# A change to a kernel

A Trainium2 kernel in Tile. Each change is traced through the code before it is run; then its result is given, and at the end why.

## The inputs

From the reference program:

~~~python
D_MODEL = 1024
BATCH = 1
SEQ = 2048
DEPTH = 1
CTX_LEN = 256
GRID_W = 64
EXPAND = 2
D_MIX = EXPAND * D_MODEL
D_S5 = D_MIX // 2
D_LRU = D_MIX - D_S5
S5_GROUP = 16
S5_GROUPS = D_S5 // S5_GROUP
S5_STATE = 64
LRU_HEADS = 16
LRU_HEAD_DIM = D_LRU // LRU_HEADS
LRU_C = 8.0
CONV_W = 4
CONV_PAD = (1, 2)
N_DIR = 2
EPS = 1e-6
kernel_name = "hybrid_s5_rglru_prefix_block"
~~~

The reference program's inputs, by name, type and shape:

~~~text
x: float32 [1, 2048, 1024]
c: float32 [1, 1024]
ctx: float32 [1, 256, 1024]
c_ctx: float32 [1024]
w_mod: float32 [1, 1024, 3072]
b_mod: float32 [1, 3072]
norm_g: float32 [1, 1024]
w_in: float32 [1, 1024, 4096]
s5_a_re: float32 [1, 2, 64, 64]
s5_a_im: float32 [1, 2, 64, 64]
s5_log_step: float32 [1, 2, 64]
s5_b_re: float32 [1, 2, 64, 64, 16]
s5_b_im: float32 [1, 2, 64, 64, 16]
s5_c_re: float32 [1, 2, 64, 16, 64]
s5_c_im: float32 [1, 2, 64, 16, 64]
s5_d: float32 [1, 1024]
s5_w_glu: float32 [1, 1024, 1024]
s5_b_glu: float32 [1, 1024]
lru_conv_w: float32 [1, 4, 1024]
lru_conv_b: float32 [1, 1024]
lru_w_a: float32 [1, 2, 16, 64, 64]
lru_b_a: float32 [1, 2, 1024]
lru_w_x: float32 [1, 2, 16, 64, 64]
lru_b_x: float32 [1, 2, 1024]
lru_lam: float32 [1, 2, 1024]
w_out: float32 [1, 2048, 1024]
final_g: float32 [1024]
~~~

## The kernel

This version passes the check below. Parts that the changes do not touch are left out, as marked.

~~~python
import math
from contextlib import ExitStack
from itertools import chain, islice
import concourse.bass as bass
import concourse.tile as tile
from concourse import mybir
from concourse.masks import make_identity
F32 = mybir.dt.float32
F32R = mybir.dt.float32r
AF = mybir.ActivationFunctionType
ALU = mybir.AluOpType
PSUM = bass.MemoryType.PSUM
DRAM = bass.MemoryType.DRAM
P = 128
D = 1024
KT = 8
L = 2048
LC = 256
ROWS = 32
EPS = 1e-6
G = 64
NCH = 144
T = 16
TWO_PI = 2.0 * math.pi
def merge(main, *sides):
    acc = [0.0] * len(sides)
    for _ in main:
        for i, (gen, rate) in enumerate(sides):
            acc[i] += rate
            while acc[i] >= 1.0:
                acc[i] -= 1.0
                next(gen, None)
def drain(gen):
    if gen is not None:
        for _ in gen:
            pass
class Block:
    def __init__(self, tc, ios):
        self.tc, self.nc = tc, tc.nc
        self.io = ios
    def constants(self, cp):
        nc, io = self.nc, self.io
        self.ident = cp.tile([P, P], F32, name="ident")
        make_identity(nc, self.ident)
        self.eps = cp.tile([P, 1], F32, name="eps")
        nc.vector.memset(self.eps, EPS)
        self.col = {}
    def columns(self, cp, tmp, rows, eng, silu=False):
        nc = self.nc
        n = sum(k for _, k in rows)
        st = tmp.tile([P, P], F32, tag="vst", bufs=2, name="vst")
        off = 0
# ... lines 53 to 57 left out
        ps = self.psT.tile([P, 512], F32, tag="t", name="psv")
# ... lines 59 to 61 left out
        off = 0
# ... lines 63 to 75 left out
    def lam_consts(self, cp, tmp):
# ... lines 77 to 79 left out
        ab, z, s, s2, acc, mx = (t(n) for n in ("lab", "lz", "ls", "ls2", "lacc", "lmx"))
# ... lines 81 to 85 left out
        v.reciprocal(out=s, in_=s)
# ... lines 87 to 92 left out
        v.tensor_mul(out=acc, in0=acc, in1=s)
        v.scalar_tensor_tensor(out=acc, in0=acc, scalar=2.0, in1=mx, op0=ALU.mult, op1=ALU.add)
        self.c8h = cp.tile([P, 16], F32, name="c8h")
        self.nc8 = cp.tile([P, 16], F32, name="nc8")
        v.tensor_scalar(out=self.c8h, in0=acc, scalar1=4.0, scalar2=None, op0=ALU.mult)
        v.tensor_scalar(out=self.nc8, in0=acc, scalar1=-8.0, scalar2=None, op0=ALU.mult)
    def adaln(self, cp, tmp):
        nc, v = self.nc, self.nc.vector
        wm = self.io["w_mod"].rearrange("o (k p) n -> p (o k) n", p=P)
        sc = self.cond = cp.tile([P, KT, 2], F32, name="cond")
        v.tensor_copy(out=sc[:, :, 0], in_=self.col["c"])
        v.tensor_copy(out=sc[:, :, 1], in_=self.col["c_ctx"])
# ... lines 105 to 107 left out
        for ch in range(9):
            row = None
            if ch < 8:
                w = tmp.tile([P, KT, 256], F32, tag="wmod", bufs=3, name="wmod")
                nc.sync.dma_start(out=w, in_=wm[:, :, ch * 256:(ch + 1) * 256])
                ps = self.psM.tile([P, 512], F32, tag="mm", name="psm")
                for k in range(KT):
                    nc.tensor.matmul(ps[0:2, :256], lhsT=sc[:, k, :], rhs=w[:, k, :], start=(k == 0), stop=(k == KT - 1))
                row = tmp.tile([2, 256], F32, tag="modrow", bufs=2, name="modrow")
                v.tensor_copy(out=row, in_=ps[0:2, :256])
            if prev is not None:
                for i in range(2):
                    nc.tensor.transpose(pm[:, 2 * ch - 2 + i, :], prev[:, i * P:(i + 1) * P], self.ident[0:2, 0:2])
            prev = row
            yield
        self.ga = cp.tile([P, 2, KT], F32, name="ga")
        self.sh = cp.tile([P, 2, KT], F32, name="sh")
        bm = self.col["b_mod"]
        for s in range(2):
            v.tensor_add(out=self.sh[:, s, :], in0=pm[:, 0:8, s], in1=bm[:, 0:8])
# ... lines 128 to 142 stand in the diff
                v.tensor_scalar(out=acc, in0=w, scalar1=c, scalar2=None, op0=ALU.mult)
            else:
                v.scalar_tensor_tensor(out=acc, in0=w, scalar=c, in1=acc, op0=ALU.mult, op1=ALU.add)
            yield
        for n in range(2):
# ... lines 148 to 155 stand in the diff
        xs = []
        rs = tmp.tile([P, 4], F32, tag="rs", bufs=3, name="rs")
        for i, src in enumerate(srcs):
            x = tmp.tile([P, D], F32, tag="xrow", bufs=10 if not act else 4, name="xrow")
            src(x)
            sq = tmp.tile([P, D], mybir.dt.bfloat16, tag="xf", bufs=2, name="sq")
            nc.scalar.activation(out=sq, in_=x, func=AF.Square, accum_out=rs[:, i:i + 1])
            xs.append(x)
        nc.scalar.activation(out=rs[:, :n], in_=rs[:, :n], func=AF.Sqrt, scale=1.0 / D, bias=self.eps)
        v.reciprocal(out=rs[:, :n], in_=rs[:, :n])
        for i, x in enumerate(xs):
            if act:
                nc.scalar.activation(out=x, in_=x, func=AF.Copy, scale=rs[:, i:i + 1])
            else:
                v.tensor_scalar(out=x, in0=x, scalar1=rs[:, i:i + 1], scalar2=None, op0=ALU.mult)
        yield
        w = n * P
        hi, lo = new()
        for k in range(KT):
# ... lines 175 to 177 left out
            xf = tmp.tile([P, 512], F32, tag="xf", bufs=2, name="xf")
            nc.scalar.activation(out=xf[:, :w], in_=ps[:, :w], func=AF.Identity, bias=self.sh[:, s, k:k + 1],
                                 scale=self.ga[:, s, k:k + 1])
            if act:
                nc.scalar.copy(out=hi[:, k, :w], in_=xf[:, :w])
            else:
                v.tensor_copy(out=hi[:, k, :w], in_=xf[:, :w])
            v.tensor_sub(out=lo[:, k, :w], in0=xf[:, :w], in1=hi[:, k, :w])
            if k % 4 == 3:
                yield
    def xrows(self, q, i):
        def load(t):
            xv = self.io["x"].rearrange("o (r c) d -> c (o r) d", c=64)
            self.nc.sync.dma_start(out=t, in_=xv[16 * q + 4 * i:16 * q + 4 * i + 4])
        return load
    def ctxrows(self, i):
        def load(t):
            self.nc.sync.dma_start(out=t, in_=self.io["ctx"][0, i * P:(i + 1) * P, :])
        return load
    def wload(self, src):
        raw = self.wp.tile([P, KT, P], F32, tag="wraw", bufs=2, name="wraw")
        self.nc.sync.dma_start(out=raw, in_=src)
        return raw
    def wsplit(self, raw, copy):
        lo = self.wp.tile([P, KT, P], F32R, tag="wlo", bufs=2, name="wlo")
        hi = self.wp.tile([P, KT, P], F32R, tag="whi", bufs=2, name="whi")
        copy(out=hi, in_=raw)
        self.nc.vector.tensor_sub(out=lo, in0=raw, in1=hi)
        return hi, lo
    def mm3(self, ps, whi, wlo, xhi, xlo, ks=range(KT)):
        nc = self.nc
        for k in ks:
            nc.tensor.matmul(ps, lhsT=whi(k), rhs=xhi(k), start=(k == 0), stop=False)
            nc.tensor.matmul(ps, lhsT=whi(k), rhs=xlo(k), start=False, stop=False)
            nc.tensor.matmul(ps, lhsT=wlo(k), rhs=xhi(k), start=False, stop=(k == KT - 1))
    def projections(self, half, kinds):
        nc = self.nc
        win = self.io["w_in"].rearrange("o (k p) n -> p (o k) n", p=P)
        base = {"u_s5": 0, "g_s5": D, "u_lru": 2 * D, "g_lru": 3 * D}
        def load(i):
            if i < len(blocks):
# ... lines 219 to 225 stand in the diff
            if group == ("g_s5",) and half:
                blocks += [("g_s5", b, [t]) for t in both for b in range(8)]
            else:
                blocks += [(kind, b, ["c"] + both if half == 0 and kind[0] == "u" else both)
                           for b in range(8) for kind in group]
        if half == 0:
            kind, n = kinds[0][0], int(2)
            blocks[:n] = [(kind, b, ["c", 0]) for b in range(n)] + [(kind, b, [1]) for b in range(n)]
        raw = load(0)
        w = split(raw, blocks[0][0])
        raw = load(1)
        for i, (kind, b, tiles) in enumerate(blocks):
# ... lines 238 to 245 stand in the diff
                ps = self.psM.tile([P, 512], F32, tag="mm", name="pp")
                for ks in (range(4), range(4, KT)):
                    self.mm3(ps[:, :n], lambda k: whi[:, k, :], lambda k: wlo[:, k, :],
                             lambda k: xh[:, k, :n], lambda k: xl[:, k, :n], ks)
                    if ks[0] == 0:
                        yield
                if kind in ("u_lru", "g_lru"):
                    o = self.stp.tile([P, 512], F32, tag="st2", bufs=2, name="ust")
                    if kind == "u_lru":
                        nc.scalar.copy(out=o[:, :n], in_=ps[:, :n])
                        pos = 0 if tl == "c" else LC + tl * 512
                        nc.scalar.dma_start(out=self.U[r, pos:pos + n], in_=o[:, :n])
                    else:
                        if half:
                            nc.scalar.activation(out=o, in_=ps, func=AF.Sigmoid)
                            nc.vector.tensor_mul(out=o, in0=ps, in1=o)
                        else:
                            nc.scalar.activation(out=o, in_=ps, func=AF.Silu)
# ... lines 264 to 272 stand in the diff
                    nc.scalar.activation(out=o.rearrange("p (j a r) -> p a j r", j=8, a=2),
                                         in_=ps.rearrange("p (a j r) -> p a j r", a=2, j=8), func=AF.Silu)
                    nc.scalar.dma_start(out=self.GS[tl, r].rearrange("d j c -> d (j c)"), in_=o)
                if tl == tiles[0] and i + 1 < len(blocks):
                    w = split(raw, blocks[i + 1][0])
# ... lines 278 to 297 stand in the diff
        tl_x = [(X0 + i * 512, 512) for i in range(4)]
# ... lines 299 to 316 stand in the diff
                v.scalar_tensor_tensor(out=xc, in0=ut[:, k:k + N], scalar=cw[:, k * 8 + b:k * 8 + b + 1],
                                       in1=xc, op0=ALU.mult, op1=ALU.add)
            return xc
        def gates(b, d, gw, xc, rr, gi):
            bias = [self.col[n][:, d * 8 + b:d * 8 + b + 1] for n in ("lru_b_a", "lru_b_x")]
            for o, n in [(0, X0)] + (tl_x if d == 0 else tl_x[::-1]):
                for w, dst in ((0, rr), (1, gi)):
                    pool, tag = ((self.psG, "g"), (self.psT, "t"))[w]
                    ps = pool.tile([P, 512], F32, tag=tag, name="pg")
                    nc.tensor.matmul(ps[:, :n], lhsT=gw[:, d, w, :], rhs=xc[:, o:o + n], start=True, stop=True)
                    nc.scalar.activation(out=dst[:, o:o + n], in_=ps[:, :n], func=AF.Sigmoid, bias=bias[w])
                yield
        def finish(b, aa, gi, tt):
            for d in range(2):
                v.scalar_tensor_tensor(out=tt[d], in0=aa[d], scalar=1.0, in1=tt[d], op0=ALU.add, op1=ALU.mult)
                v.tensor_mul(out=gi[d], in0=gi[d], in1=tt[d])
                yield
                f = (lambda t, s: t[:, s]) if d == 0 else (lambda t, s: t[:, s][:, ::-1])
                init = tt[d][:, LC - 1:LC] if d == 0 else tt[d][:, 0:1]
                v.tensor_tensor_scan(out=f(tt[d], c_), data0=f(aa[d], c_), data1=f(gi[d], c_), initial=0.0,
                                     op0=ALU.mult, op1=ALU.add)
                v.tensor_tensor_scan(out=f(tt[d], x_), data0=f(aa[d], x_), data1=f(gi[d], x_), initial=init,
                                     op0=ALU.mult, op1=ALU.add)
# ... lines 340 to 360 stand in the diff
                gi.append(big("gi", 3))
                for i, _ in enumerate(gates(b, d, gw, xc, rr[d], gi[d])):
                    if i % 2 == 0:
# ... lines 364 to 383 stand in the diff
        for _ in prev:
            yield
    def s5_params(self, sp, tmp):
        nc, v = self.nc, self.nc.vector
        S, B3 = [P, G], [P, G, T]
        tt = lambda n: tmp.tile(S, F32, tag="prm_" + n, bufs=1, name="prm_" + n)
        raw = {}
        for nm in ("s5_a_re", "s5_a_im"):
            st = tmp.tile([G, 2, 64], F32, tag="prm_st", bufs=2, name="prm_st")
            nc.sync.dma_start(out=st, in_=self.io[nm][0].rearrange("d g n -> g d n"))
            ps = self.psT.tile([P, 512], F32, tag="t", name="psp")
            nc.tensor.transpose(ps[:, :G], st.rearrange("g d n -> g (d n)"), self.ident[:G, :G])
            raw[nm] = tt(nm)
            v.tensor_copy(out=raw[nm], in_=ps[:, :G])
        step = tt("step")
        for d in range(2):
            nc.sync.dma_start(out=step[d * 64:(d + 1) * 64, :],
                              in_=self.io["s5_log_step"][0, d:d + 1, :].to_broadcast([64, G]))
        yield
        ar, ai = raw["s5_a_re"], raw["s5_a_im"]
        nc.scalar.activation(out=step, in_=step, func=AF.Exp)
        mag, th, k, sn, cs, t1 = tt("mag"), tt("th"), tt("k"), tt("sn"), tt("cs"), tt("t1")
        v.tensor_mul(out=mag, in0=ar, in1=step)
        nc.scalar.activation(out=mag, in_=mag, func=AF.Exp)
        v.tensor_mul(out=th, in0=ai, in1=step)
        MAGIC = 12582912.0
        v.tensor_scalar(out=k, in0=th, scalar1=1.0 / TWO_PI, scalar2=MAGIC, op0=ALU.mult, op1=ALU.add)
# ... lines 411 to 415 left out
        for c in (c1, c2, c3):
            v.scalar_tensor_tensor(out=th, in0=k, scalar=-c, in1=th, op0=ALU.mult, op1=ALU.add)
# ... lines 418 to 458 left out
        v.reciprocal(out=den, in_=den)
# ... lines 460 to 478 left out
        for nm, q, sign in (("s5_c_re", 0, 1.0), ("s5_c_im", 1, -1.0)):
            tv = self.CE[:, q].rearrange("p (a b) h -> p a (b h)", b=8)
            for half in range(2):
                st = self.stp.tile([P, 512], F32, tag="st2", bufs=2, name="cst").rearrange(
                    "p (a d n) -> p a d n", a=4, d=2)
                for d in range(2):
                    src = self.io[nm][0, d, half * 32:(half + 1) * 32].rearrange("(a b) h n -> (b h) a n", b=8)
# ... lines 486 to 506 left out
    def s5_tables(self, tp):
        nc, v = self.nc, self.nc.vector
        def product(o, sh, pR, pI, x, xsw):
            t = tp.tile(sh, F32, tag="ot", bufs=1, name="ot")
# ... lines 511 to 555 left out
        def store(gq, pk):
            kk = self.stp.tile([P, 512], F32, tag="st2", bufs=2, name="kk")
            nc.scalar.copy(out=kk[:, 0:240], in_=pk[1][:, 0:240])
            nc.scalar.copy(out=kk[:, 256:496], in_=pk[0][:, 16:256])
            k0 = kk[:, 240:256]
            v.scalar_tensor_tensor(out=k0, in0=self.dmask, scalar=self.dcol[:, gq:gq + 1], in1=pk[0][:, 0:16],
                                   op0=ALU.mult, op1=ALU.add)
            v.tensor_add(out=k0, in0=k0, in1=pk[1][:, 240:256])
            for q, n in ((0, 1), (1, 2), (3, 1)):
                r = 32 * q + q % 2 * 16
                nc.gpsimd.dma_start(out=self.KD[4 * gq + q:4 * gq + q + n].rearrange("g h l k -> (g h) (l k)"),
                                    in_=kk[r:r + 16 * n, 0:496])
        made, quads, done = {}, {}, None
        for gp in range(G // 2 + 4):
# ... lines 570 to 584 left out
    def s5_skip(self, cp, tmp):
        nc, v = self.nc, self.nc.vector
        st = tmp.tile([16, 4, 2, T], F32, name="dst")
        for e in range(2):
            nc.sync.dma_start(out=st[:, :, e], in_=self.flat("s5_d").rearrange("(a b h) -> a b h", b=4, h=T))
        ps = self.psT.tile([P, 512], F32, tag="t", name="psd")
# ... lines 591 to 596 left out
    def s5_inputs(self, gp, zt, hb):
        nc = self.nc
        for gl in range(32):
            g = hb * 32 + gl
            gi = gl % 2
# ... lines 602 to 608 left out
            ps = self.psM.tile([P, 512], F32, tag="mm", name="pw")
# ... lines 610 to 617 left out
            src = pw[:, :, 16:].rearrange("p c (q r) -> p c q r", q=4)
# ... lines 619 to 622 left out
    def load_u(self, gp, g):
        u = gp.tile([P, 2, 4, NCH], F32, tag="u", bufs=2, name="u")
        for kt in range(2):
            src = self.ZU[kt, g * 16:(g + 4) * 16].rearrange("(g h) j c -> (h j) g c", g=4)
            self.nc.sync.dma_start(out=u[:, kt], in_=src)
        return u
    def s5_scan(self, sp, zt, hb):
# ... lines 630 to 633 left out
        for s in range(NCH):
            cur, nxt = zt[:, :, :, s], zt[:, :, :, s + 1]
# ... lines 636 to 640 left out
    def s5_outputs(self, gp, go, zt, hb):
        nc = self.nc
        for gl in range(32):
            g = hb * 32 + gl
            gi = gl % 2
# ... lines 646 to 648 left out
            if gi == 0:
                e = gp.tile([P, 2, 2, T, T], F32, tag="t2", bufs=2, name="et")
                src = self.ED[g // 4].rearrange("p (c a) -> p c a", c=2)[:, :, g % 4 * 256:g % 4 * 256 + 512]
                nc.sync.dma_start(out=e.rearrange("p c g j h -> p c (g j h)"), in_=src)
                ps = self.psM.tile([P, 512], F32, tag="mm", name="py")
# ... lines 654 to 656 left out
            src = bass.AP(tensor=kd.tensor, offset=kd.offset, ap=[[31 * T, 16], [T, 8], [1, 24 * T]])
# ... lines 658 to 662 left out
            nc.scalar.copy(out=hv[64:128], in_=z[64:128][:, :, ::-1].rearrange("p c (r q) -> p c q r", q=4))
            for a in range(2):
                o = py[:, gi, a, :]
                ms = lambda t: t[:, a * 8:(a + 1) * 8, :].rearrange("p j h -> p (j h)")
                for i in range(2):
                    nc.tensor.matmul(o, lhsT=ms(m[:, i * 8:i * 8 + T]), rhs=u[:, i, 16:], start=(i == 0), stop=False)
                for i in range(2):
                    nc.tensor.matmul(o, lhsT=ms(e[:, i, gi]), rhs=h[:, i, :], start=False, stop=(i == 1))
            if gi == 1:
                y = self.stp.tile([P, 512], F32, tag="st2", bufs=2, name="y").rearrange("p (a n) -> p a n", a=4)
# ... lines 673 to 677 left out
    def whalf(self, pool, src, tag, out, n, gate=False, rp=None):
        nc = self.nc
        cs = slice(n * 512, (n + 1) * 512)
        w = pool.tile([P, 2, KT, 512], F32R, tag=tag, bufs=1, name=tag)
        hi, lo = w[:, 0], w[:, 1]
        out.append((hi, lo))
        def load(k):
            raw = (rp or self.stp).tile([P, 512], F32, tag="st2", bufs=2, name="wfraw")
            nc.sync.dma_start(out=raw, in_=src[k * P:(k + 1) * P, cs])
            return raw
        nxt = load(0)
        yield
        for k in range(KT):
            raw = nxt
            if k + 1 < KT:
                nxt = load(k + 1)
            if gate:
                nc.vector.tensor_mul(out=raw, in0=raw, in1=self.gt[:, cs])
            nc.scalar.copy(out=hi[:, k, :], in_=raw)
            nc.vector.tensor_sub(out=lo[:, k, :], in0=raw, in1=hi[:, k, :])
# ... lines 698 to 742 stand in the diff
                self.mm3(ps, lambda k: hi[:, k, :], lambda k: lo[:, k, :],
# ... lines 744 to 750 stand in the diff
        bg = self.col["s5_b_glu"]
        ZD = self.ZD.rearrange("(b p) j a c -> p b (j a c)", p=P)
        N = 256
        def load(jp):
            y = op.tile([P, KT, N], F32, tag="y3", bufs=3, name="y3")
            src = self.YT[:, :, jp].rearrange("(b g) h a c -> (g h) b (a c)", b=8)
            nc.sync.dma_start(out=y, in_=src)
            return y
        ys = {0: self.split(op, load(0))}
        raw = {1: load(1)}
        yield
        order = [(jp, c) for c in range(2) for jp in range(2)] + [(jp, c) for jp in range(2, 8) for c in range(2)]
        def store(jp, c):
            cs = slice(c * 4, c * 4 + 4)
            nc.scalar.dma_start(out=ZD[:, cs, jp * N:(jp + 1) * N], in_=ys[jp][0][:, cs, :])
        for i, (jp, c) in enumerate(order):
            y, yh, yl = ys[jp]
            ghi, glo = wg[c]
            for bl in range(4):
                b = c * 4 + bl
                if bl % 2 == 0:
                    gs = op.tile([P, 2, 4, 2, 32], F32, tag="gs", bufs=2, name="gs")
                    for e in range(2):
                        src = self.GS[:, (b + e) * P:(b + e + 1) * P, jp * 2:jp * 2 + 2, :]
                        nc.sync.dma_start(out=gs[:, e].rearrange("p q j c -> p q (j c)"),
                                          in_=src.rearrange("q p j c -> p q (j c)"))
                ps = self.psM.tile([P, 512], F32, tag="mm", name="pgl")
                bs = slice(bl * P, (bl + 1) * P)
                self.mm3(ps[:, :N], lambda k: ghi[:, k, bs], lambda k: glo[:, k, bs],
                         lambda k: yh[:, k, :], lambda k: yl[:, k, :])
                if bl == 3 and c == 1 and jp + 2 < 8:
                    raw[jp + 2] = load(jp + 2)
                sg = op.tile([P, N], F32, tag="sg", bufs=2, name="sg")
                nc.scalar.activation(out=sg, in_=ps[:, :N], func=AF.Sigmoid, bias=bg[:, b:b + 1])
# ... lines 785 to 787 left out
                if bl == 1 and i > 0:
                    store(*order[i - 1])
                if bl == 2 and i + 1 < len(order) and order[i + 1][0] not in ys:
                    ys[order[i + 1][0]] = self.split(op, raw[order[i + 1][0]])
                yield
        store(*order[-1])
    def split(self, op, y):
        yh = op.tile([P, KT, 256], F32R, tag="yh", bufs=2, name="yh")
        yl = op.tile([P, KT, 256], F32R, tag="yl", bufs=2, name="yl")
        for h in range(2):
            hs = slice(h * 4, h * 4 + 4)
            self.nc.scalar.copy(out=yh[:, hs], in_=y[:, hs])
            self.nc.vector.tensor_sub(out=yl[:, hs], in0=y[:, hs], in1=yh[:, hs])
        return y, yh, yl
    def tail(self, op, hp, ws):
        nc, v = self.nc, self.nc.vector
        fg = hp.tile([P, D], F32, name="fg")
        nc.sync.dma_start(out=fg, in_=self.flat("final_g").unsqueeze(0).to_broadcast([P, D]))
        out = self.io["out"].rearrange("o t d -> (o t) d")
        ZD = self.ZD.rearrange("(b p) j a c -> p b (j a c)", p=P)
        def load(jp):
            y = op.tile([P, KT, 256], F32, tag="y3", bufs=3, name="y3")
# ... lines 810 to 842 stand in the diff
        with ExitStack() as es:
            pool = lambda st, name, side="left", **k: st.enter_context(
                tc.tile_pool(name=name, bufs=k.pop("bufs", 1), **({} if "space" in k else {"side": side}), **k))
            dp = pool(es, "dram", space=DRAM)
            dt = lambda n, s: dp.tile(s, F32, name=n)
            self.U = dt("U", [D, LC + L])
            self.GL = dt("GL", [D, L])
            self.YL = dt("YL", [D, L])
            self.ZU = dt("ZU", [2, D, 8, NCH])
# ... lines 852 to 857 stand in the diff
            self.KD = dt("KD", [G, T, 31, T])
            self.psM = pool(es, "psM", bufs=4, space=PSUM)
            self.psG = pool(es, "psG", bufs=2, space=PSUM)
            self.psT = pool(es, "psT", bufs=2, space=PSUM)
            self.cp = cp = pool(es, "cp")
            eW = ExitStack()
            with ExitStack() as eP:
                self.wp = pool(eP, "wp", "right")
                self.stp = pool(eP, "stp", "right")
                self.xh = {}
                def new(pl, q):
                    def make():
                        n = LC if q == "c" else 512
                        t = pl().tile([P, 2, KT, n], F32R, tag=f"x{q}", bufs=1, name=f"x{q}")
# ... lines 872 to 875 left out
                with ExitStack() as eA, ExitStack() as eS:
                    xa = pool(eA, "xa")
                    sp = pool(eS, "sp", "right")
                    with ExitStack() as eX:
                        tx = pool(eX, "tx", "right")
                        x1 = {}
                        gens = [self.xhat(tx, new(lambda: xa, "c"), [self.ctxrows(i) for i in range(2)], 1, False),
                                self.xhat(tx, new(lambda: xa, 0), xrows(0), 0, False),
                                self.xhat(tx, new(lambda: x1["p"], 1), xrows(1), 0, False)]
                        with ExitStack() as eT, ExitStack() as eU:
                            tm = pool(eT, "tm")
                            tu = pool(eU, "tu", "right")
# ... lines 888 to 892 left out
                            for _ in range(9):
# ... lines 894 to 897 left out
                            drain(ad)
# ... lines 899 to 901 left out
                        drain(gens[0])
                        next(gens[1])
                        next(gens[2])
                        drain(gens[1])
                        drain(gens[2])
                        self.lam_consts(cp, tx)
                    def prepare():
                        self.spb = pool(eS, "spb", "right")
                        yield from par
                        with ExitStack() as eT:
                            yield from self.s5_tables(pool(eT, "tp", "right"))
                        eS.close()
                        self.xb = pool(eP, "xb", "right")
                        with ExitStack() as eT:
# ... lines 916 to 937 stand in the diff
                outs = [self.s5_outputs(gp, go, zts[h], h) for h in range(2)]
                wl, wg, ws = [], [], []
# ... lines 940 to 961 stand in the diff
                glu = self.glu(og, wg)
                next(glu)
                drain(side)
            wgp = pool(eW, "wgp", "right")
            wsp = pool(es, "wsp")
            drain(self.whalf(wgp, self.io["s5_w_glu"][0], "wg", wg, 1, rp=wsp))
            load = chain(*(self.whalf(wsp, wout[:D], f"ws{n}", ws, n, True, wsp) for n in range(2)))
            merge(glu, [load, 0.3])
            drain(load)
            eW.close()
            drain(self.tail(og, pool(es, "hp", "right"), ws))
_INS = ["x", "c", "ctx", "c_ctx", "w_mod", "b_mod", "norm_g", "w_in", "s5_a_re", "s5_a_im", "s5_log_step",
        "s5_b_re", "s5_b_im", "s5_c_re", "s5_c_im", "s5_d", "s5_w_glu", "s5_b_glu", "lru_conv_w", "lru_conv_b",
        "lru_w_a", "lru_b_a", "lru_w_x", "lru_b_x", "lru_lam", "w_out", "final_g"]
_OUTS = [((1, 2048, 1024), "float32")]
def kernel(**inputs):
# ... lines 978 to 980 left out
    from concourse import mybir as _mybir
    from concourse.bass_utils import run_bass_kernel_spmd as _run
    nc = _bacc.Bacc("TRN2", target_bir_lowering=False, num_devices=1)
    arrays, ios = {}, {}
    for name in _INS:
        a = _np.ascontiguousarray(inputs[name])
        arrays[f"in_{name}_dram"] = a
        ios[name] = nc.dram_tensor(f"in_{name}_dram", a.shape, _mybir.dt.from_np(a.dtype), kind="ExternalInput").ap()
    shape, dtype = _OUTS[0]
    ios["out"] = nc.dram_tensor("out_0_dram", shape, _mybir.dt.from_np(_np.dtype(dtype)), kind="ExternalOutput").ap()
# ... lines 991 to 994 left out
~~~

## The check

Each version is built for the chip and then run in the instruction-level simulator with its race detector on. The run must end, and the outputs must be finite and agree with the reference within bounds. A version can fail by a data race, a semaphore race, a deadlock, NaN or inf, wrong values, a read of memory that it has not written, or a refusal by the build. The simulator fills memory that was never written with NaN and refuses most reads of bytes that still belong to an earlier tile. Tile gives a tile its slot at its first write; tiles of one tag take their slots in the order in which the code first writes them, while other ready work may be reordered; a deadlock over slots is found when the kernel is built.

## Change 1, to the kernel above

~~~diff
--- before.py
+++ after.py
@@ -128,15 +128,14 @@
             v.tensor_add(out=self.ga[:, s, :], in0=pm[:, 8:16, s], in1=bm[:, 8:16])
             v.scalar_tensor_tensor(out=self.ga[:, s, :], in0=self.ga[:, s, :], scalar=1.0,
                                    in1=self.col["norm_g"], op0=ALU.add, op1=ALU.mult)
-    def gate_row(self, pool, tmp):
+    def gate_row(self, tmp):
         nc, v = self.nc, self.nc.vector
-        self.gt = pool.tile([P, D], F32, name="gt")
-        ones = tmp.tile([P, P], F32, name="ones")
-        acc = self.stp.tile([P, T, 80], F32, tag="st4", bufs=2, name="gacc").rearrange("p a b -> p (a b)")[:, :D]
+        gt, acc = (tmp.tile([P, D], F32, tag="xrow", bufs=4, name=n) for n in ("gt", "gacc"))
+        ones = tmp.tile([P, P], F32, tag="xf", bufs=2, name="ones")
         v.memset(ones, 1.0)
-        nc.sync.dma_start(out=self.gt, in_=self.io["b_mod"][0:1, 2 * D:3 * D].to_broadcast([P, D]))
+        nc.sync.dma_start(out=gt, in_=self.io["b_mod"][0:1, 2 * D:3 * D].to_broadcast([P, D]))
         for k in range(KT):
-            w = self.wp.tile([P, D], F32, tag="wraw", bufs=2, name="wgt")
+            w = tmp.tile([P, D], F32, tag="xrow", bufs=4, name="wgt")
             nc.sync.dma_start(out=w, in_=self.io["w_mod"][0, k * P:(k + 1) * P, 2 * D:3 * D])
             c = self.cond[:, k, 0:1]
             if k == 0:
@@ -148,8 +147,9 @@
             sl = slice(n * 512, (n + 1) * 512)
             ps = self.psT.tile([P, 512], F32, tag="t", name="psg")
             nc.tensor.matmul(ps, lhsT=ones, rhs=acc[:, sl], start=True, stop=True)
-            v.tensor_add(out=self.gt[:, sl], in0=ps, in1=self.gt[:, sl])
-            yield
+            v.tensor_add(out=gt[:, sl], in0=ps, in1=gt[:, sl])
+            yield
+        nc.scalar.dma_start(out=self.GT, in_=gt[0:1, :])
     def xhat(self, tmp, new, srcs, s, act):
         nc, v = self.nc, self.nc.vector
         n = len(srcs)
@@ -219,7 +219,8 @@
                 cs = base[blocks[i][0]] + blocks[i][1] * P
                 return self.wload(win[:, :, cs:cs + P])
         def split(raw, kind):
-            return self.wsplit(raw, nc.vector.tensor_copy if half and kind != "g_s5" else nc.scalar.copy)
+            with self.tc.high_priority(offset=250):
+                return self.wsplit(raw, nc.vector.tensor_copy if half and kind != "g_s5" else nc.scalar.copy)
         both = [2 * half, 2 * half + 1]
         blocks = []
         for group in kinds:
@@ -238,8 +239,7 @@
             whi, wlo = w
             r = slice(b * P, (b + 1) * P)
             if kind == "u_s5":
-                off = 16 if half == 0 else 0
-                st = self.stp.tile([P, T, 64 + off], F32, tag="st4", bufs=2, name="zst")
+                st = self.stp.tile([P, T, 64], F32, tag="st4", bufs=1, name="zst")
             for tl in tiles:
                 n = 256 if tl == "c" else 512
                 xh, xl = self.xh[tl]
@@ -264,9 +264,12 @@
                         nc.scalar.dma_start(out=self.GL[r, tl * 512:tl * 512 + 512], in_=o)
                 elif kind == "u_s5":
                     if tl == "c":
-                        nc.scalar.copy(out=st[:, ::-1, 0:16], in_=ps[:, :256].rearrange("p (c j) -> p j c", j=T))
+                        sc = self.stp.tile([P, T, 16], F32, tag="st2", bufs=2, name="zsc")
+                        nc.scalar.copy(out=sc[:, ::-1, :], in_=ps[:, :256].rearrange("p (c j) -> p j c", j=T))
+                        for kt in range(2):
+                            nc.sync.dma_start(out=self.ZU[kt, r, :, 0:16], in_=sc[:, kt * 8:kt * 8 + 8, :])
                     else:
-                        o = off + (tl % 2) * 32
+                        o = (tl % 2) * 32
                         nc.scalar.copy(out=st[:, ::-1, o:o + 32], in_=ps.rearrange("p (j r) -> p j r", j=T))
                 else:
                     o = self.stp.tile([P, 512], F32, tag="st2", bufs=2, name="gst")
@@ -278,20 +281,10 @@
                     raw = load(i + 2)
                 yield
             if kind == "u_s5":
-                cs = slice(80, NCH) if half else slice(0, 80)
+                cs = slice(80, NCH) if half else slice(16, 80)
                 for kt in range(2):
                     nc.sync.dma_start(out=self.ZU[kt, r, :, cs], in_=st[:, kt * 8:kt * 8 + 8, :])
-    def lru_weights(self, lp, b):
-        nc = self.nc
-        gw = lp.tile([P, 2, 2, P], F32, tag="gw", bufs=2, name="gw")
-        nc.gpsimd.memset(gw[0:64, :, :, 64:128], 0.0)
-        nc.gpsimd.memset(gw[64:128, :, :, 0:64], 0.0)
-        for w, name in enumerate(("lru_w_a", "lru_w_x")):
-            for e in range(2):
-                src = self.io[name][0, :, 2 * b + e].rearrange("d i j -> i d j")
-                nc.sync.dma_start(out=gw[e * 64:(e + 1) * 64, :, w, e * 64:(e + 1) * 64], in_=src)
-        return gw
-    def lru(self, lp):
+    def lru(self, lp, le):
         nc, v = self.nc, self.nc.vector
         X0 = LC + 3
         N = X0 + L
@@ -299,18 +292,27 @@
         cw, cb = self.col["lru_conv_w"], self.col["lru_conv_b"]
         c_, x_ = slice(0, LC), slice(X0, N)
         rows = lambda b: slice(b * P, (b + 1) * P)
-        big = lambda tag, n: lp.tile([P, N], F32, tag=tag, bufs=n, name=tag)
+        big = lambda tag, n, pool=lp: pool.tile([P, N], F32, tag=tag, bufs=n, name=tag)
+        def weights(b):
+            gw = le.tile([P, 2, 2, P], F32, tag="gw", bufs=2, name="gw")
+            nc.gpsimd.memset(gw[0:64, :, :, 64:128], 0.0)
+            nc.gpsimd.memset(gw[64:128, :, :, 0:64], 0.0)
+            for w, name in enumerate(("lru_w_a", "lru_w_x")):
+                for e in range(2):
+                    src = self.io[name][0, :, 2 * b + e].rearrange("d i j -> i d j")
+                    es = slice(e * 64, e * 64 + 64)
+                    nc.sync.dma_start(out=gw[es, :, w, es], in_=src)
+            return gw
         def load(b):
-            gw = self.lru_weights(lp, b)
-            ut = lp.tile([P, N + 3], F32, tag="ut", bufs=1, name="ut")
+            ut = le.tile([P, N + 3], F32, tag="ut", bufs=1, name="ut")
             nc.gpsimd.memset(ut[:, 0:1], 0.0)
             nc.gpsimd.memset(ut[:, LC + 1:LC + 4], 0.0)
             nc.gpsimd.memset(ut[:, N + 1:N + 3], 0.0)
             nc.sync.dma_start(out=ut[:, 1:1 + LC], in_=self.U[rows(b), 0:LC])
             nc.sync.dma_start(out=ut[:, X0 + 1:X0 + 1 + L], in_=self.U[rows(b), LC:])
-            return gw, ut
+            return ut
         def conv(b, ut):
-            xc = big("xc", 1)
+            xc = big("xc", 1, le)
             nc.scalar.activation(out=xc, in_=ut[:, 1:1 + N], func=AF.Identity, bias=cb[:, b:b + 1],
                                  scale=cw[:, 8 + b:9 + b])
             for k in (0, 2, 3):
@@ -340,21 +342,17 @@
                 yield
             v.tensor_add(out=tt[1][:, x_], in0=tt[1][:, x_], in1=tt[0][:, x_])
             yo = big("rr", 3)[:, :L].rearrange("p (j q r) -> p j q r", j=T, q=4)
-            for q in range(4):
-                g = lp.tile([P, 512], F32, tag="gl", bufs=1, name="gl")
-                nc.sync.dma_start(out=g, in_=self.GL[rows(b), q * 512:(q + 1) * 512])
-                v.tensor_mul(out=yo[:, :, q, :],
-                             in0=tt[1][:, X0 + q * 512:X0 + (q + 1) * 512].rearrange("p (j r) -> p j r", j=T),
-                             in1=g.rearrange("p (j r) -> p j r", j=T))
+            g = big("gi", 3)[:, :L]
+            nc.sync.dma_start(out=g, in_=self.GL[rows(b), :])
+            v.tensor_mul(out=yo, in0=tt[1][:, x_].rearrange("p (q j r) -> p j q r", q=4, j=T),
+                         in1=g.rearrange("p (q j r) -> p j q r", q=4, j=T))
             nc.gpsimd.dma_start(out=self.YL[rows(b), :], in_=yo.rearrange("p j q r -> p (j q r)"))
             yield
-        gw, ut = load(0)
-        xc = conv(0, ut)
+        gw = weights(0)
+        xc = conv(0, load(0))
         yield
         prev = iter(())
         for b in range(8):
-            if b < 7:
-                gw2, ut = load(b + 1)
             rr, gi, tt = [], [], []
             for d in range(2):
                 rr.append(big("rr", 3))
@@ -364,20 +362,26 @@
                         next(prev, None)
                     yield
             drain(prev)
+            if b < 7:
+                gw2, ut = weights(b + 1), load(b + 1)
             for d in range(2):
-                tt.append(big("tt", 2))
-                nc.scalar.activation(out=tt[d], in_=rr[d], func=AF.Tanh, scale=self.c8h[:, d * 8 + b:d * 8 + b + 1])
+                tt.append(big("tt", 3))
+                th = nc.scalar.activation(out=tt[d], in_=rr[d], func=AF.Tanh,
+                                          scale=self.c8h[:, d * 8 + b:d * 8 + b + 1])
             for d in range(2):
                 v.tensor_mul(out=gi[d], in0=gi[d], in1=xc)
             yield
-            for d in range(2):
-                nc.scalar.activation(out=rr[d], in_=rr[d], func=AF.Exp, scale=self.nc8[:, d * 8 + b:d * 8 + b + 1])
+            with self.tc.issue_after(th.ins):
+                for d in range(2):
+                    ex = nc.scalar.activation(out=rr[d], in_=rr[d], func=AF.Exp,
+                                              scale=self.nc8[:, d * 8 + b:d * 8 + b + 1])
             yield
             if b < 7:
                 gw, xc = gw2, conv(b + 1, ut)
             yield
-            for d in range(2):
-                nc.scalar.activation(out=tt[d], in_=tt[d], func=AF.Sqrt)
+            with self.tc.issue_after(ex.ins):
+                for d in range(2):
+                    nc.scalar.activation(out=tt[d], in_=tt[d], func=AF.Sqrt)
             yield
             yield
             prev = finish(b, rr, gi, tt)
@@ -698,45 +702,50 @@
             yield
     def tok_rows(self, ap, j):
         return ap.rearrange("(r q j) d -> j q r d", q=4, j=T)[j]
-    def out_lru(self, wl):
+    def out_lru(self, wl, hr):
         nc = self.nc
-        x = self.io["x"].rearrange("o t d -> (o t) d")
         def load(j):
             src = self.YL.rearrange("(b p) t -> p b t", p=P)[:, :, j * P:(j + 1) * P]
             raw = self.wload(src)
-            ht = self.stp.tile([P, T, 80], F32, tag="st4", bufs=2, name="hres").rearrange("p a b -> p (a b)")[:, :D]
-            nc.sync.dma_start(out=ht, in_=self.tok_rows(x, j))
+            if j % 2:
+                ht = self.stp.tile([P, T, 64], F32, tag="st4", bufs=1, name="hr1").rearrange("p a b -> p (a b)")
+            else:
+                ht = hr.tile([P, D], F32, tag="hr", bufs=1, name="hr0")
             return raw, ht
         def store(j, ht):
             nc.gpsimd.dma_start(out=self.HP[j], in_=ht)
-        split = lambda ld: (*self.wsplit(ld[0], nc.scalar.copy), ld[1])
+        def split(ld):
+            with self.tc.high_priority(offset=150):
+                return (*self.wsplit(ld[0], nc.scalar.copy), ld[1])
+        def put(ht):
+            return lambda cs, ps: nc.scalar.copy(out=ht[:, cs], in_=ps)
         first = [split(load(j)) for j in range(2)]
+        ld = load(2)
         yield
-        for n in range(2):
-            cs = slice(n * 512, (n + 1) * 512)
-            pss = [self.psM.tile([P, 512], F32, tag="mm", name="po") for _ in first]
-            for k in range(KT):
-                for (hi, lo, _), ps in zip(first, pss):
-                    self.mm3(ps, lambda k: hi[:, k, :], lambda k: lo[:, k, :],
-                             lambda k: wl[n][0][:, k, :], lambda k: wl[n][1][:, k, :], (k,))
-                yield
-            for (_, _, ht), ps in zip(first, pss):
-                nc.vector.tensor_add(out=ht[:, cs], in0=ps, in1=ht[:, cs])
-        for j in range(2):
-            store(j, first[j][2])
-        nxt = split(load(2))
+        pss = [self.psM.tile([P, 512], F32, tag="mm", name="po") for _ in first]
+        for k in range(KT):
+            for (hi, lo, _), ps in zip(first, pss):
+                self.mm3(ps, lambda k: hi[:, k, :], lambda k: lo[:, k, :],
+                         lambda k: wl[0][0][:, k, :], lambda k: wl[0][1][:, k, :], (k,))
+            yield
+        for (_, _, ht), ps in zip(first, pss):
+            put(ht)(slice(0, 512), ps)
+        for j, (hi, lo, ht) in enumerate(first):
+            yield from self.out_tile(hi, lo, wl, put(ht), (1,))
+            store(j, ht)
+            if j == 0:
+                nxt = split(ld)
         for j in range(2, T):
             hi, lo, ht = nxt
-            for i, _ in enumerate(self.out_tile(hi, lo, wl, ht)):
+            for i, _ in enumerate(self.out_tile(hi, lo, wl, put(ht))):
                 if i == 0 and j + 1 < T:
                     ld = load(j + 1)
                 if i == 2 and j + 1 < T:
                     nxt = split(ld)
                 yield
             store(j, ht)
-    def out_tile(self, hi, lo, w, ht):
-        v = self.nc.vector
-        for n in range(2):
+    def out_tile(self, hi, lo, w, put, halves=(0, 1)):
+        for n in halves:
             cs = slice(n * 512, (n + 1) * 512)
             ps = self.psM.tile([P, 512], F32, tag="mm", name="po")
             for ks in (range(4), range(4, KT)):
@@ -744,7 +753,7 @@
                          lambda k: w[n][0][:, k, :], lambda k: w[n][1][:, k, :], ks)
                 if ks[0] == 0:
                     yield
-            v.tensor_add(out=ht[:, cs], in0=ps, in1=ht[:, cs])
+            put(cs, ps)
             yield
     def glu(self, op, wg):
         nc, v = self.nc, self.nc.vector
@@ -810,33 +819,51 @@
             nc.sync.dma_start(out=y, in_=ZD[:, :, jp * 256:(jp + 1) * 256])
             return y
         pos = [jp + 8 * a for jp in range(8) for a in range(2)]
+        x = self.io["x"].rearrange("o t d -> (o t) d")
         def rows(j):
-            ht = hp.tile([P, D], F32, tag="ht", bufs=4, name="ht")
+            ht = hp.tile([P, D], F32, tag="ht", bufs=3, name="ht")
+            xt = hp.tile([P, D], F32, tag="xt", bufs=2, name="xt")
             nc.sync.dma_start(out=ht, in_=self.HP[pos[j]])
+            nc.sync.dma_start(out=xt, in_=self.tok_rows(x, pos[j]))
+            return ht, xt
+        def base(ht, xt):
+            v.tensor_mul(out=ht, in0=ht, in1=self.gt)
+            v.tensor_add(out=ht, in0=ht, in1=xt)
             return ht
         nxt = self.split(op, load(0))
         yn = load(1)
-        hts = [rows(0), rows(1)]
+        ht = base(*rows(0))
+        hts = [rows(1)]
         for jp in range(8):
             _, yh, yl = nxt
             for i in range(2):
                 j = jp * 2 + i
-                ht = hts.pop(0)
+                ss = hp.tile([P, 3], F32, tag="fss", bufs=2, name="fss")
+                ot = hp.tile([P, D], F32, tag="ot", bufs=2, name="ot")
+                def put(cs, ps):
+                    v.tensor_add(out=ht[:, cs], in0=ps, in1=ht[:, cs])
+                    n = cs.start // 512
+                    nc.scalar.activation(out=ot[:, cs], in_=ht[:, cs], func=AF.Square, accum_out=ss[:, n:n + 1])
                 cs = slice(i * P, (i + 1) * P)
-                drain(self.out_tile(yh[:, :, cs], yl[:, :, cs], ws, ht))
+                drain(self.out_tile(yh[:, :, cs], yl[:, :, cs], ws, put))
                 if i == 0 and jp < 7:
                     nxt = self.split(op, yn)
                 if i == 1 and jp < 6:
                     yn = load(jp + 2)
                 if j + 2 < T:
                     hts.append(rows(j + 2))
-                ot = hp.tile([P, D], F32, tag="ot", bufs=2, name="ot")
-                ss = hp.tile([P, 1], F32, tag="fss", bufs=2, name="fss")
-                nc.scalar.activation(out=ot, in_=ht, func=AF.Square, accum_out=ss)
-                nc.scalar.activation(out=ss, in_=ss, func=AF.Sqrt, scale=1.0 / D, bias=self.eps)
-                v.reciprocal(out=ss, in_=ss)
-                v.scalar_tensor_tensor(out=ot, in0=ht, scalar=ss, in1=fg, op0=ALU.mult, op1=ALU.mult)
-                nc.gpsimd.dma_start(out=self.tok_rows(out, pos[j]), in_=ot)
+                v.tensor_add(out=ss[:, 2:3], in0=ss[:, 0:1], in1=ss[:, 1:2])
+                nc.scalar.activation(out=ss[:, 2:3], in_=ss[:, 2:3], func=AF.Sqrt, scale=1.0 / D, bias=self.eps)
+                v.reciprocal(out=ss[:, 2:3], in_=ss[:, 2:3])
+                for n in range(2):
+                    cs = slice(n * 512, (n + 1) * 512)
+                    v.scalar_tensor_tensor(out=ot[:, cs], in0=ht[:, cs], scalar=ss[:, 2:3], in1=fg[:, cs],
+                                           op0=ALU.mult, op1=ALU.mult)
+                    if j == T - 1:
+                        nc.sync.dma_start(out=self.tok_rows(out, pos[j])[:, :, cs], in_=ot[:, cs])
+                if j < T - 1:
+                    nc.gpsimd.dma_start(out=self.tok_rows(out, pos[j]), in_=ot)
+                    ht = base(*hts.pop(0))
                 yield
     def build(self):
         tc, nc = self.tc, self.nc
@@ -852,6 +879,7 @@
             self.GS = dt("GS", [4, D, T, 32])
             self.YT = dt("YT", [G, T, 8, 2, P])
             self.ZD = dt("ZD", [D, 8, 2, P])
+            self.GT = dt("GT", [1, D])
             self.HP = dt("HP", [T, P, D])
             self.ED = dt("ED", [G // 4, P, 2048])
             self.WD = dt("WD", [G, P, 512])
@@ -916,22 +944,22 @@
                             tx = pool(eT, "tx2", "right")
                             for q in (2, 3):
                                 yield from self.xhat(tx, new(lambda: self.xb, q), xrows(q), 0, True)
+                            yield from self.gate_row(tx)
                     side = prepare()
-                    merge(self.projections(0, (("u_lru",), ("u_s5",), ("g_lru",), ("g_s5",))), [side, 0.5])
+                    merge(self.projections(0, (("u_lru",), ("u_s5",), ("g_lru",), ("g_s5",))), [side, 0.55])
                     drain(side)
-                fp = pool(es, "fp")
                 proj = self.projections(1, (("u_lru", "g_lru"), ("u_s5",), ("g_s5",)))
                 with ExitStack() as eL:
-                    lp = pool(eL, "lp")
-                    lru = self.lru(lp)
-                    gate = self.gate_row(fp, lp)
-                    merge(islice(proj, 12), [gate, 1.2])
-                    drain(gate)
-                    merge(islice(proj, 92), [lru, 1.7])
+                    lru = self.lru(pool(eL, "lp"), pool(eL, "le"))
+                    drain(islice(proj, 8))
+                    merge(islice(proj, 100), [lru, 1.5])
                     drain(lru)
+                fp = pool(es, "fp")
+                self.gt = fp.tile([P, D], F32, name="gt")
                 zp0 = pool(es, "zp0")
                 e3 = ExitStack()
-                gp, zp1, go = pool(e3, "gp"), pool(e3, "zp1"), pool(e3, "go")
+                hr = pool(eP, "hr", "right")
+                gp, zp1, go = pool(e3, "gp", "right"), pool(e3, "zp1"), pool(e3, "go")
                 zts = [zp.tile([P, 2, 32, NCH + 1], F32, tag=f"z{i}", name=f"z{i}") for i, zp in enumerate((zp0, zp1))]
                 sin = [self.s5_inputs(gp, zts[h], h) for h in range(2)]
                 scans = [self.s5_scan(gp, zts[h], h) for h in range(2)]
@@ -940,22 +968,23 @@
                 wout = self.io["w_out"][0]
                 merge(islice(proj, 8), [sin[0], 4.0])
                 drain(sin[0])
-                load = self.whalf(self.xb, wout[D:], "x2", wl, 0, True)
+                load = self.whalf(self.xb, wout[D:], "x2", wl, 0)
                 merge(proj, [sin[1], 2.0], [scans[0], 6.0], [load, 0.7])
                 merge(sin[1], [load, 0.5], [scans[0], 2.0])
                 drain(load)
-                side = self.out_lru(wl)
+                side = self.out_lru(wl, hr)
                 next(side)
-                load = self.whalf(self.xb, wout[D:], "x3", wl, 1, True)
+                load = self.whalf(self.xb, wout[D:], "x3", wl, 1)
                 next(load)
-                for _ in range(16):
+                for _ in range(12):
                     next(load, None)
                     next(side)
                 merge(scans[0], [scans[1], 0.9], [side, 0.28])
                 merge(outs[0], [scans[1], 3.0], [side, 0.5])
                 merge(scans[1], [side, 0.2])
+                nc.sync.dma_start(out=self.gt, in_=self.GT.to_broadcast([P, D]))
                 load = self.whalf(zp0, self.io["s5_w_glu"][0], "z0", wg, 0)
-                merge(outs[1], [side, 0.7], [load, 0.3])
+                merge(outs[1], [side, 0.6], [load, 0.3])
                 drain(load)
                 e3.close()
                 og = pool(es, "og")
~~~

### Trace

1. Hunks in order.
   - `gate_row` takes `tx2` tiles (tags `xrow`, `xf`) and ends with a DMA to DRAM `GT`.
   - `split` in `projections` runs under `high_priority`.
   - `zst` becomes [P,16,64], `st4` bufs=1; the context part goes through `zsc` in `st2`.
   - `lru`: pools `lp`/`le`, `load` after the gates, `gl` replaced by a `gi` tile, `tt` bufs=3, `issue_after`.
   - `out_lru`: no residual, tiles from `hr` and `st4`, evacuation by ScalarE, wl[1] used per tile.
   - `tail`: `base` applies gate and residual, statistics per half, `xt` added.
   - `build`: `GT`, rates, pool order, later load of `self.gt`, ungated `wl`.

2. `gate_row`. `gt` and `acc` hold two of four `xrow` slots to the end, and the eight `w` tiles rotate through the other two. First writes come as gt (DMA), w0, acc, w1, and so on. `w(k)` is read once by VectorE, so w2 waits only for w0's reader. `ones` is 512 B in the 2 KiB `xf` slot. Every row of `gt` is the same sum (ones times acc plus broadcast b_mod), so `gt[0:1, :]` fills `GT` [1,D] completely. `self.GT.to_broadcast([P, D])` is read later, at the DMA before `outs[1]`, after `drain(side)` of `prepare`. Tile orders that read on the write. Closed.

3. `zst`. Half 0 tiles are c, 0, 1. Tile 0 fills columns 0:32, tile 1 fills 32:64, and both leave to ZU columns 16:80 (64 wide). `zsc` [P,16,16] is 1 KiB in a 2 KiB `st2` slot and goes to ZU 0:16 as [P,8,16] twice. Half 1 writes 80:144, also 64. All 144 columns are written. The split of `blocks[:2]` concerns only `kinds[0][0]`, which is u_lru, so no u_s5 block is cut between tiles. With bufs=1 the next `zst` waits for two DMA reads that depend on nothing later. Closed.

4. Could lru read U before projection writes it? Half 1 yields twice per tile. Block pair (u_lru b, g_lru b) is 8 yields, with U rows b complete after 8b+4 and GL rows b after 8b+8. `drain(islice(proj, 8))` completes b=0, so `load(0)` is covered. The lru generator has 1 initial yield and then 15 per b (10 gates, 5 others). `load(b+1)` is emitted at next number 12+15b, which at rate 1.5 is merge step 8+10b.
   - b=0: step 8, total 16; U rows 1 need 12.
   - b=3: step 38, total 46; rows 4 need 36.
   - b=6: step 68, total 76; rows 7 need 60.
   GL rows b are read in `finish(b)`, during b+1's gates and later still. They hold.

5. `gi` now carries three tiles per b in 3 slots. `finish` has five yields, advanced at gate indices 0, 2, 4 of each direction. First writes go gi0(b), gi1(b), g(b-1), gi0(b+1), gi1(b+1), g(b). gi0(b+1) can use the slot of g(b-1), whose multiply is traced before. gi1(b+1) needs gi0(b) released by the d=0 scans, emitted on finish's second advance, in the d=0 gates. g(b) needs gi1(b), whose scans come on the fourth advance, while g is written on the fifth. `rr` with `yo` has the same sequence. No circle.

6. `xc`, `ut`, `gw`. `ut` bufs=1: `load(b+1)` follows conv(b). `xc` bufs=1: conv(b+1) follows the gates and `tensor_mul(... in1=xc)`. `gw` has 2 slots. The view `"p (q j r) -> p j q r"` on `tt[1][:, x_]` (2048 columns) and on `g` matches the old per-q slices, index q*512+j*32+r. The added order edges run tanh to exp to sqrt, all forward on ScalarE. Closed.

7. Projection progress. The half 1 total is 64+32+32=128 yields. After 8+100+8=116, the t=2 blocks of g_s5 (yields 97 to 112) are past, so overwriting tag `x2` by `whalf` follows its last reader in trace order. `sin` is created after 108, past u_s5's end at 96, so ZU is complete. `x3` is taken after proj is exhausted.

8. `out_lru`. `next(load)` appends wl[1] and stops. Trips 1 to 8 run whalf k=0..7 beside the wl[0] accumulation. Trip 9 starts `out_tile(..., (1,))`, and all of wl[1] is traced by then. Trips 10 to 12 finish j=0 and j=1. Does `load(2)` deadlock on `hr` bufs=1? Its `hr0` tile is first written by `put` of j=2, after `store(0, ht)`, so the slot at first write is free by then. `whi`/`wlo`: split(2) follows j=0's last matmul, and split(3) at j=2, i==2 follows j=1's. Two `psM` banks are held by `pss` and two remain. The odd tiles use `st4`, whose last `zst` is gone once proj ends. `put` copies PSUM to SBUF on ScalarE, which is legal.

9. Arithmetic. HP now holds lru times W without gate; `base` gives HP*gt+x. `ws` keeps `True`, so the s5 part is gated in its weights. `self.gt` is written by the DMA before `ws` loading and before tail. The same sum as before results.

10. `tail`. Live at j: ht(j), ht(j+1), ht(j+2) in 3 slots; xt(j+1), xt(j+2) in 2 slots, xt(j) consumed by `base`. At j=14 the pop takes rows(15); at j=15 nothing pops. `put` closes over the current `ht`, `ss`, `ot`, rebound only after the drain. ss columns 0 and 1 come from the two Squares, and column 2 is their sum. Both halves of `ot` are rewritten before any DMA.

11. Space, tail. fp 4096, z0 37120, og at least 63488 (y3 24576, yh/yl 32768, gs 4096, sg 2048), wsp 69632, hp fg 4096 + ht 12288 + xt 8192 + ot 8192 = 32768 plus two fss slots. The printed sum is 207104 B plus about 64, leaving about 5.6 KB of about 212,800 for `cp`. The glu phase, which fits in the prior version, has the same terms with `wgp` 32768 in place of hp; the tail exceeds it only by fss. `cp` is partly left out, but the printed columns are small. In the lru phase, lp 9*9228, le 22564, right side 98304 give 203920, below the earlier figure because `fp`, `gl` and one `st4` left. The `gp` phase swaps 10240 of `st4` for 4096 plus `hr` 4096.

12. Pool order. `lp` then `le` close last-in first-out; `hr` sits above `xb` on the right and `gp` above `hr`. `e3.close()` removes `gp` before eP ends. Closed.

13. `high_priority` is not defined in the printed lines. It changes only order among ready work, and the tags' first-write order is as traced. The riskiest new accesses are the earlier U reads, closed by `drain(islice(proj, 8))` and rate 1.5, and the shared `gi` slot, closed by the d=1 scan before `g`. No fault was found; the remaining doubt is the thin tail space. The forecast is a pass.

Verdict before the run: it passes the check (chance of passing: 87 in 100).

### Result

The version passed the check.

## Why change 1 passed

A near version produced NaN or inf:

~~~text
NonfiniteError: U_57 has 65536 nan elements, 25%
~~~

From that version to this one:

~~~diff
--- before.py
+++ after.py
@@ -354,6 +354,4 @@
         prev = iter(())
         for b in range(8):
-            if b < 7:
-                gw2, ut = weights(b + 1), load(b + 1)
             rr, gi, tt = [], [], []
             for d in range(2):
@@ -365,4 +363,6 @@
                     yield
             drain(prev)
+            if b < 7:
+                gw2, ut = weights(b + 1), load(b + 1)
             for d in range(2):
                 tt.append(big("tt", 3))
~~~

The place most easily broken is the read of `self.U[rows(b), LC:]` in `load(b + 1)`, because projection writes U while `lru` runs. What counts is the order in which the code writes the two, since Tile takes its dependencies from that order.

Half 1 writes U rows 1 for tile 2 before yield 10 and for tile 3 between yields 11 and 12. In the passing version `load(1)` stands after `drain(prev)`, so it is traced at the twelfth `next`: merge step 8 at rate 1.5, total yield 16. Both writes are traced by then.

The near version has `gw2, ut = weights(b + 1), load(b + 1)` at the loop's top. That is the second `next`, merge step 2, total yield 10: tile 3's DMA is not yet traced, so no dependency on it can exist. The missing part is 128 by 512 = 65536 of 128 by 2048 = 262144 elements, exactly the message's 25%. The message names `U_57`, not the instruction, so the block is likely. Later loads at the top would have held: b=1 falls at total 20 and needs 20.

The kernel before the change also loaded at the top; `merge(islice(proj, 12), [gate, 1.2])` protected it. This change starts `lru` after 8 yields.

On a chip. No chip run of this version is shown, and a pass in the simulator leaves that open.

The trace in hindsight. Step 4 decided it: it counted `load(b+1)` at next number 12+15b, total 16 against the 12 needed for b=0, 46 against 36 for b=3 and 76 against 60 for b=6; all recount correctly. Step 13 names the same early U reads as the riskiest access.

One printed sentence is false. Step 10 says that both halves of `ot` are rewritten before any DMA, but at j=15 the `nc.sync.dma_start` of the first half stands in the loop before the second half is rewritten. Each half is still rewritten before its own DMA, so the verdict does not change.

The run settles the thin tail space of step 11 and the `high_priority` call of step 13. Step 11 rested partly on left-out lines for `cp`, and step 13 on a method that is not printed.

To carry over. When a change starts a consumer generator earlier or moves its loads from a DRAM tile, count the merge steps to each load and check that every producer write of those rows is traced before it; here the early trips are the tightest.
